# A change to a kernel

A Trainium2 kernel in Tile. Each change is traced through the code before it is run; then its result is given, and at the end why.

## The inputs

From the reference program:

~~~python
D_MODEL = 1024
BATCH = 1
SEQ = 2048
DEPTH = 1
N_META = 16
MIX_WIDTH = D_MODEL
POOL_WIDTH = MIX_WIDTH // 2
POOL_WINDOWS = (2, 4, 8, 16)
POOL_GROUPS = len(POOL_WINDOWS)
POOL_GROUP_DIM = POOL_WIDTH // POOL_GROUPS
ATTN_WIDTH = MIX_WIDTH - POOL_WIDTH
N_HEADS = 4
V_DIM = ATTN_WIDTH // N_HEADS
QK_DIM = V_DIM // 2
QK_COLS = N_HEADS * 2 * QK_DIM
IN_COLS = POOL_WIDTH + 2 * QK_COLS + ATTN_WIDTH
D_FF = 2816
CONV_WIDTH = 3
Q_BLOCK = 128
EPS = 1e-6
kernel_name = "hymba_pool_diffattn_convglu"
_drawn_inputs = setup_inputs
def setup_inputs(seed: int = 0) -> dict:
    key = jax.random.key(seed)
    ks = jax.random.split(key, 20)
    f32 = jnp.float32
    nrm = lambda k, shape, s: (jax.random.normal(k, shape, f32) * s)
    Dp = DEPTH
    return {
        "x": nrm(ks[0], (BATCH, SEQ, D_MODEL), 1.0),
        "meta_tokens": nrm(ks[1], (N_META, D_MODEL), 1.0),
        "norm_mix_g": 1.0 + nrm(ks[2], (Dp, D_MODEL), 0.02),
        "w_in": nrm(ks[3], (Dp, D_MODEL, IN_COLS), D_MODEL ** -0.5),
        "w_pool": nrm(ks[4], (Dp, POOL_GROUPS, POOL_GROUP_DIM, POOL_GROUP_DIM), POOL_GROUP_DIM ** -0.5),
        "b_pool": nrm(ks[5], (Dp, POOL_GROUPS, POOL_GROUP_DIM), 0.02),
        "pool_scale": 1.0 + nrm(ks[6], (Dp, POOL_WIDTH), 0.05),
        "q_norm_g": 1.0 + nrm(ks[7], (Dp, QK_DIM), 0.02),
        "k_norm_g": 1.0 + nrm(ks[8], (Dp, QK_DIM), 0.02),
        "lambda_q1": nrm(ks[9], (Dp, QK_DIM), 0.1),
        "lambda_k1": nrm(ks[10], (Dp, QK_DIM), 0.1),
        "lambda_q2": nrm(ks[11], (Dp, QK_DIM), 0.1),
        "lambda_k2": nrm(ks[12], (Dp, QK_DIM), 0.1),
        "subln_g": 1.0 + nrm(ks[13], (Dp, V_DIM), 0.02),
        "w_out": nrm(ks[14], (Dp, MIX_WIDTH, D_MODEL), MIX_WIDTH ** -0.5),
        "norm_ffn_g": 1.0 + nrm(ks[15], (Dp, D_MODEL), 0.02),
        "w_up": nrm(ks[16], (Dp, D_MODEL, 2 * D_FF), D_MODEL ** -0.5),
        "conv_w": nrm(ks[17], (Dp, CONV_WIDTH, 2 * D_FF), 0.3) + jnp.array([0.0, 0.0, 1.0], f32)[None, :, None],
        "conv_b": nrm(ks[18], (Dp, 2 * D_FF), 0.02),
        "w_down": nrm(ks[19], (Dp, D_FF, D_MODEL), D_FF ** -0.5),
    }
def setup_inputs(seed=0):
    import zlib
    import numpy as np
    out = dict(_drawn_inputs(seed))
    spreads = {}
    factors = {'b_pool': 4.328,
     'q_norm_g': 5.251,
     'k_norm_g': 5.686,
     'lambda_q1': 7.69,
     'lambda_k1': 8.0,
     'subln_g': 5.651,
     'norm_ffn_g': 3.887,
     'conv_b': 4.372,
     'pool_scale': 4.313,
     'lambda_q2': 8.0,
     'lambda_k2': 8.0}
    for name, (base, spread) in spreads.items():
        noise = np.random.default_rng([zlib.crc32(name.encode()), seed]).standard_normal(out[name].shape)
        drawn = base * np.exp(spread * noise) if base else spread * noise
        out[name] = __import__('jax').numpy.asarray(drawn.astype(out[name].dtype))
    for name, factor in factors.items():
        out[name] = (out[name] * factor).astype(out[name].dtype)
    return out
~~~

## The kernel

This version passes the check below.

~~~python
from contextlib import ExitStack
import concourse.bass as bass
import concourse.tile as tile
from concourse import mybir
from concourse.masks import make_identity
from concourse._compat import with_exitstack
F32 = mybir.dt.float32
F32R = mybir.dt.float32r
BF16 = mybir.dt.bfloat16
AF = mybir.ActivationFunctionType
ALU = mybir.AluOpType
AX = mybir.AxisListType
PSUM = bass.MemoryType.PSUM
P = 128
D = 1024
KC = D // P
NX = 2048
NM = 16
L = NX + NM
NB = NX // P
H = 4
DH = 64
FF = 2816
NF = FF // P
EPS = 1e-6
WINDOWS = (2, 4, 8, 16)
LAM_INIT = 0.2
NEG = -1.0e30
P1_BUFS = 4
P2_BUFS = 2
AT_BUFS = 3
PV_LAG = 1
LEAD = 0.85
LEAD3 = 0.9
GROUPS = (0, 1, 2, 3)
@with_exitstack
def layer_kernel(
    ctx: ExitStack,
    tc: tile.TileContext,
    x, meta, norm_mix_g, w_in, w_pool, b_pool, pool_scale, q_norm_g, k_norm_g,
    lq1, lk1, lq2, lk2, subln_g, w_out, norm_ffn_g, w_up, conv_w, conv_b, w_down, out,
):
    nc = tc.nc
    nc.scalar.preload_act_table_set("natural_log_exp_and_others")
    x2 = x[0]
    out2 = out[0]
    nT_d = tc.dram_tile([2, KC, P, L], F32, name="nT_d")
    qk_d = [tc.dram_tile([2, 2, P, L], F32, name=f"qk_d{h}") for h in range(H)]
    v_d = [tc.dram_tile([L, 2, P], F32, name=f"v_d{h}") for h in range(H)]
    mix_d = tc.dram_tile([2, 2, 4, P, L], F32, name="mix_d")
    n2_d = tc.dram_tile([KC, P, L], F32, name="n2_d")
    h1_d = tc.dram_tile([L, D], F32, name="h1_d")
    h2_d = tc.dram_tile([NX, D], F32, name="h2_d")
    const = ctx.enter_context(tc.tile_pool(name="const", bufs=1))
    ident = const.tile([P, P], F32, name="ident")
    make_identity(nc, ident)
    ident_bf = const.tile([P, P], BF16, name="ident_bf")
    nc.vector.tensor_copy(ident_bf, ident)
    mask_f = const.tile([P, P], F32, name="mask_f")
    nc.gpsimd.memset(mask_f, 0.0)
    nc.gpsimd.affine_select(
        out=mask_f, in_=mask_f, pattern=[[-1, P]], compare_op=ALU.is_ge,
        fill=NEG, base=0, channel_multiplier=1,
    )
    mask_bf = const.tile([P, P], BF16, name="mask_bf")
    nc.vector.tensor_copy(mask_bf, mask_f)
    ones_m = const.tile([P, P], F32, name="ones_m")
    nc.vector.memset(ones_m, 1.0 / P)
    eps_t = const.tile([P, 1], F32, name="eps_t")
    nc.vector.memset(eps_t, EPS)
    qgain = const.tile([P, 1], F32, name="qgain")
    kgain = const.tile([P, 1], F32, name="kgain")
    for c in range(2):
        nc.sync.dma_start(qgain[c * DH:(c + 1) * DH, :], q_norm_g.rearrange("o d -> d o"))
        nc.sync.dma_start(kgain[c * DH:(c + 1) * DH, :], k_norm_g.rearrange("o d -> d o"))
    nc.vector.tensor_scalar(qgain, qgain, DH ** -0.5, None, ALU.mult)
    sub_g = const.tile([P, 1], F32, name="sub_g")
    nc.sync.dma_start(sub_g, subln_g.rearrange("o d -> d o"))
    nc.vector.tensor_scalar(sub_g, sub_g, 1.0 - LAM_INIT, None, ALU.mult)
    bp = const.tile([P, 4], F32, name="bp")
    nc.sync.dma_start(bp, b_pool[0].rearrange("g p -> p g"))
    psc = const.tile([P, 4], F32, name="psc")
    nc.sync.dma_start(psc, pool_scale[0].rearrange("(g p) -> p g", p=P))
    lamv = const.tile([P, 4, DH], F32, name="lamv")
    for i, t in enumerate((lq1, lk1, lq2, lk2)):
        nc.sync.dma_start(lamv[:, i, :], t[0].partition_broadcast(P))
    lamp = const.tile([P, 2, DH], F32, name="lamp")
    nc.vector.tensor_tensor(lamp, lamv[:, 0::2, :], lamv[:, 1::2, :], ALU.mult)
    lams = const.tile([P, 2], F32, name="lams")
    nc.vector.tensor_reduce(lams, lamp, AX.X, ALU.add)
    nc.scalar.activation(lams, lams, AF.Exp)
    lamrow = const.tile([P, 2], F32, name="lamrow")
    nc.vector.memset(lamrow[:, 0:1], 1.0)
    nc.vector.tensor_tensor(lamrow[:, 1:2], lams[:, 1:2], lams[:, 0:1], ALU.subtract)
    nc.vector.tensor_scalar(lamrow[:, 1:2], lamrow[:, 1:2], LAM_INIT, None, ALU.subtract)
    def rsqrt_small(pool, ms, shape, tag):
        rows = ms.shape[0]
        ln = pool.tile(shape, F32, name=f"{tag}_ln")[:rows]
        y = pool.tile(shape, F32, name=f"{tag}_y")[:rows]
        t = pool.tile(shape, F32, name=f"{tag}_t")[:rows]
        r = pool.tile(shape, F32, name=f"{tag}_r")[:rows]
        nc.scalar.activation(ln, ms, AF.Ln)
        nc.scalar.activation(y, ln, AF.Exp, scale=-0.5)
        nc.vector.scalar_tensor_tensor(t, y, -0.5, y, ALU.mult, ALU.mult)
        nc.vector.tensor_tensor(t, t, ms, ALU.mult)
        nc.vector.scalar_tensor_tensor(r, t, 1.5, y, ALU.add, ALU.mult)
        return r
    def rms_rows(pool, h, T, tag):
        ss = pool.tile([P, 1], F32, name=f"{tag}_ss")[:T]
        junk = pool.tile([P, D], BF16, name=f"{tag}_junk", bufs=1)[:T]
        nc.scalar.activation(junk, h, AF.Square, accum_out=ss)
        nc.vector.tensor_scalar(ss, ss, 1.0 / D, EPS, ALU.mult, ALU.add)
        return rsqrt_small(pool, ss, [P, 1], tag)
    def split(src, hi, lo):
        nc.scalar.copy(hi, src)
        nc.vector.tensor_tensor(lo, src, hi.bitcast(F32), ALU.subtract)
    def transpose_split(ps_pool, n, T, hi, lo):
        for half in range(2):
            pt = ps_pool.tile([P, 4, P], F32, name="pt")
            for j in range(4):
                kc = half * 4 + j
                nc.tensor.transpose(pt[:, j, :T], n[:T, kc * P:(kc + 1) * P], ident[:T, :T])
            split(pt[:, :, :T], hi[:, half * 4:half * 4 + 4, :T], lo[:, half * 4:half * 4 + 4, :T])
    def mm3(ps, pairs):
        n = len(pairs)
        for i, (a_hi, a_lo, b_hi, b_lo) in enumerate(pairs):
            nc.tensor.matmul(ps, a_hi, b_hi, start=(i == 0), stop=False)
            nc.tensor.matmul(ps, a_hi, b_lo, start=False, stop=False)
            nc.tensor.matmul(ps, a_lo, b_hi, start=False, stop=(i == n - 1))
    LEFT = dict(side="left", reuse_waits="tile")
    RIGHT = dict(side="right", reuse_waits="tile")
    kv = [tc.alloc_tile_pool(name="kv0", bufs=1, **RIGHT), None]
    wip = tc.alloc_tile_pool(name="wip", bufs=1, **RIGHT)
    inp = tc.alloc_tile_pool(name="inp", bufs=2, **RIGHT)
    nrm = tc.alloc_tile_pool(name="nrm", bufs=2, **RIGHT)
    sml = ctx.enter_context(tc.tile_pool(name="sml", bufs=3, **LEFT))
    def load_w(h):
        whi, wlo = [], []
        src = w_in[0, :, 512:2048].rearrange("k (a c) -> k a c", a=3)[:, :, h * P:(h + 1) * P]
        for kc in range(KC):
            raw = wip.tile([P, 3 * P], F32, name="wraw", bufs=2)
            hi = wip.tile([P, 3 * P], F32R, name=f"whi{kc}")
            lo = wip.tile([P, 3 * P], F32R, name=f"wlo{kc}")
            nc.sync.dma_start(raw.rearrange("p (a c) -> p a c", a=3), src[kc * P:(kc + 1) * P])
            split(raw, hi, lo)
            whi.append(hi)
            wlo.append(lo)
        return whi, wlo
    def block(b):
        return (NM, 0) if b < 0 else (P, NM + b * P)
    def norm_block(b, ptr, g_row):
        T, pos = block(b)
        h = nrm.tile([P, D], F32, name="h", bufs=3)
        nc.sync.dma_start(h[:T], meta if b < 0 else x2[b * P:(b + 1) * P, :])
        r = rms_rows(nrm, h[:T], T, "n1")
        n = nrm.tile([P, D], F32, name="n")
        nc.vector.scalar_tensor_tensor(n[:T], h[:T], r, g_row[:T], ALU.mult, ALU.mult)
        if b % 2:
            nT = inp.tile([P, 2, KC, P], F32R, name="nT")
        else:
            nT = nrm.tile([P, 2, KC, P], F32R, name="nTa")
        transpose_split(ptr, n, T, nT[:, 0], nT[:, 1])
        nc.sync.dma_start(
            nT_d[:, :, :, pos:pos + T].rearrange("a k p t -> p (a k) t"),
            nT[:, :, :, :T].rearrange("p a k t -> p (a k) t").bitcast(F32))
        return nT
    def qkv_block(h, b, nT, whi, wlo, ppm, ptr):
        T, pos = block(b)
        ps = ppm.tile([P, 512], F32, name="pm")
        mm3(ps[:T, :3 * P], [(nT[:, 0, kc, :T], nT[:, 1, kc, :T], whi[kc], wlo[kc]) for kc in range(KC)])
        sq = inp.tile([P, 2 * P], F32, name="sq", bufs=1)
        nc.scalar.activation(sq[:T], ps[:T, :2 * P], AF.Square)
        ss = sml.tile([P, 4], F32, name="ssq")[:T]
        nc.vector.tensor_reduce(ss, sq[:T].rearrange("p (a d) -> p a d", d=DH), AX.X, ALU.add)
        nc.vector.tensor_scalar(ss, ss, 1.0 / DH, EPS, ALU.mult, ALU.add)
        vt = inp.tile([P, 2, P], F32R, name="vt")
        split(ps[:T, 2 * P:3 * P], vt[:T, 0], vt[:T, 1])
        nc.sync.dma_start(v_d[h][pos:pos + T], vt[:T].bitcast(F32))
        r2 = rsqrt_small(sml, ss, [P, 4], "qk")
        qn = inp.tile([P, 2 * P], F32, name="qn")
        nc.vector.tensor_tensor(
            qn[:T].rearrange("p (a d) -> p a d", d=DH),
            ps[:T, :2 * P].rearrange("p (a d) -> p a d", d=DH),
            r2.unsqueeze(2).broadcast_to([T, 4, DH]),
            ALU.mult,
        )
        return qn
    def qk_store(h, b, qn, ptr):
        T, pos = block(b)
        pt = ptr.tile([P, 4, P], F32, name="pt")
        qT = inp.tile([P, 2, 2, P], F32R, name="qT")
        for g, gain in enumerate((qgain, kgain)):
            nc.tensor.transpose(pt[:, g, :T], qn[:T, g * P:(g + 1) * P], ident[:T, :T])
            nc.scalar.activation(qT[:, 0, g, :T], pt[:, g, :T], AF.Copy, scale=gain)
            nc.vector.scalar_tensor_tensor(
                qT[:, 1, g, :T], pt[:, g, :T], gain, qT[:, 0, g, :T].bitcast(F32),
                ALU.mult, ALU.subtract,
            )
        nc.sync.dma_start(
            qk_d[h][:, :, :, pos:pos + T].rearrange("a s p t -> p (a s) t"),
            qT[:, :, :, :T].rearrange("p a s t -> p (a s) t").bitcast(F32),
        )
    def alloc_kv(h):
        pool = kv[h % 2]
        ks = pool.tile([P, 2, L], F32R, name=f"ks{h % 2}")
        vs = pool.tile([P, NB, 2, P], F32R, name=f"vs{h % 2}")
        vm = pool.tile([NM, 2, P], F32R, name=f"vm{h % 2}")
        return ks, vs, vm
    def load_kv(h, part, tiles):
        ks, vs, vm = tiles
        t0, t1 = (0 if part == 0 else NM + part * 512), NM + (part + 1) * 512
        for a in range(2):
            nc.sync.dma_start(
                ks[a * DH:(a + 1) * DH, :, t0:t1].bitcast(F32),
                qk_d[h][a, 1, :, t0:t1].rearrange("(c d) t -> d c t", c=2),
            )
        if part == 0:
            nc.sync.dma_start(vm.bitcast(F32), v_d[h][0:NM])
        nc.sync.dma_start(
            vs[:, 4 * part:4 * part + 4].bitcast(F32),
            v_d[h][NM + part * 512:t1].rearrange("(b p) a e -> p b a e", p=P))
    class Mixer:
        def __init__(self, pool, groups, width, eng):
            self.pool, self.groups, self.width, self.G = pool, groups, NM + width, len(groups)
            self.eng = eng
            n, g0 = self.G, groups[0]
            self.whi, self.wlo = [], []
            for kc in range(KC):
                raw = pool.tile([P, n * P], F32, name="uraw")
                nc.sync.dma_start(raw, w_in[0, kc * P:(kc + 1) * P, g0 * P:(g0 + n) * P])
                hi = pool.tile([P, n * P], F32R, name=f"uhi{kc}", bufs=1)
                lo = pool.tile([P, n * P], F32R, name=f"ulo{kc}", bufs=1)
                split(raw, hi, lo)
                self.whi.append(hi)
                self.wlo.append(lo)
            praw = pool.tile([P, n, P], F32, name="praw", bufs=1)
            nc.sync.dma_start(praw, w_pool[0, g0:g0 + n].rearrange("g c d -> c g d"))
            self.phi = pool.tile([P, n, P], F32R, name="phi", bufs=1)
            self.plo = pool.tile([P, n, P], F32R, name="plo", bufs=1)
            split(praw, self.phi, self.plo)
            self.cnt = pool.tile([P, n, NM], F32, name="cnt", bufs=1)
            for t in range(NM):
                nc.gpsimd.memset(self.cnt[:, :, t:t + 1], 1.0 / (t + 1))
            for i, g in enumerate(groups):
                nc.gpsimd.memset(self.cnt[:, i, WINDOWS[g] - 1:], 1.0 / WINDOWS[g])
        def next_tile(self, prev, end):
            uT = self.pool.tile([P, self.G, self.width], F32, name="uT")
            if prev is None:
                nc.gpsimd.memset(uT[:, :, 0:NM], 0.0)
            else:
                nc.gpsimd.tensor_copy(uT[:, :, 0:NM], prev[:, :, end - NM:end])
            return uT
        def pool_block(self, first, i, uT, n, p0, ppm):
            g = self.groups[i]
            w = WINDOWS[g]
            end = NM + n
            s = uT[:, i]
            step = 1
            while step < w:
                s2 = self.pool.tile([P, self.width], F32, name="ps")
                self.eng.tensor_tensor(
                    s2[:, 2 * step - 1:end], s[:, 2 * step - 1:end], s[:, step - 1:end - step], ALU.add)
                s = s2
                step *= 2
            yield
            d = self.pool.tile([P, self.width], F32, name="pd")
            nc.vector.scalar_tensor_tensor(
                d[:, NM:end], s[:, NM:end], 1.0 / w, uT[:, i, NM:end], ALU.mult, ALU.subtract)
            if first:
                nc.vector.tensor_tensor(d[:, NM:2 * NM], s[:, NM:2 * NM], self.cnt[:, i], ALU.mult)
                nc.vector.tensor_tensor(d[:, NM:2 * NM], d[:, NM:2 * NM], uT[:, i, NM:2 * NM], ALU.subtract)
            dhl = self.pool.tile([P, 2, self.width], F32R, name="pdhl")
            nc.scalar.copy(dhl[:, 0, NM:end], d[:, NM:end])
            self.eng.tensor_tensor(dhl[:, 1, NM:end], d[:, NM:end], dhl[:, 0, NM:end].bitcast(F32), ALU.subtract)
            yield
            ps = ppm.tile([P, 512], F32, name="pm")[:, :n]
            mm3(ps, [(self.phi[:, i], self.plo[:, i], dhl[:, 0, NM:end], dhl[:, 1, NM:end])])
            y = self.pool.tile([P, self.width], F32, name="py")[:, :n]
            nc.vector.tensor_scalar(y, ps, bp[:, g:g + 1], psc[:, g:g + 1], ALU.add, ALU.mult)
            yh = self.pool.tile([P, 2, self.width], F32R, name="pyh")[:, :, :n]
            nc.scalar.copy(yh[:, 0], y)
            yield
            self.eng.tensor_tensor(yh[:, 1], y, yh[:, 0].bitcast(F32), ALU.subtract)
            nc.sync.dma_start(
                mix_d[0, :, g, :, p0:p0 + n].rearrange("a p t -> p a t"), yh.bitcast(F32))
    upl = tc.alloc_tile_pool(name="upl", bufs=2, **RIGHT)
    GT = 2 * P
    with tc.tile_pool(name="apm", bufs=4, space=PSUM, reuse_waits="tile") as ppm, \
            tc.tile_pool(name="aptr", bufs=4, space=PSUM, reuse_waits="tile") as ptr:
        g_row = nrm.tile([P, D], F32, name="g_row", bufs=1)
        nc.sync.dma_start(g_row, norm_mix_g[0].partition_broadcast(P))
        nTs = [norm_block(-1, ptr, g_row)]
        wcur = load_w(0)
        nTs.append(norm_block(0, ptr, g_row))
        mixer = Mixer(upl, GROUPS, NM + GT, nc.vector)
        NA = len(GROUPS)
        def u_block(b, nT):
            T, pos = block(b)
            ps = ppm.tile([P, 512], F32, name="pm")[:, :NA * P]
            mm3(ps[:T], [
                (nT[:, 0, kc, :T], nT[:, 1, kc, :T], mixer.whi[kc], mixer.wlo[kc]) for kc in range(KC)])
            un = upl.tile([P, NA * P], F32, name="un")
            nc.scalar.copy(un[:T], ps[:T])
            return un
        def u_transpose(b, un, uT):
            T, pos = block(b)
            pt = ptr.tile([P, 4, P], F32, name="pt")[:, :NA]
            for g in range(NA):
                nc.tensor.transpose(pt[:, g, :T], un[:T, g * P:(g + 1) * P], ident[:T, :T])
            off = NM if b < 0 else NM + (NM if b < 2 else 0) + (b % 2) * P
            nc.scalar.copy(uT[:, :, off:off + T], pt[:, :, :T])
        kv0 = alloc_kv(0)
        last = None
        uT = None
        todo = []
        def advance(n):
            for t in list(todo[:n]):
                if next(t, 0) == 0:
                    todo.remove(t)
        for b in range(-1, NB):
            nT = nTs.pop(0)
            qn = qkv_block(0, b, nT, *wcur, ppm, ptr)
            if b + 2 < NB:
                nTs.append(norm_block(b + 2, ptr, g_row))
            advance(4)
            un = u_block(b, nT)
            if last is not None:
                qk_store(0, *last, ptr)
            if b % 4 == 0 and b > 0:
                load_kv(0, b // 4 - 1, kv0)
            last = (b, qn)
            if b < 0 or (b % 2 == 0 and b > 0):
                uT = mixer.next_tile(uT, NM + GT + (NM if b == 2 else 0))
            advance(4)
            u_transpose(b, un, uT)
            if b >= 0 and b % 2 == 1:
                first = b == 1
                p0 = 0 if first else NM + (b - 1) * P
                for i in range(NA):
                    todo.append(mixer.pool_block(first, i, uT, GT + (NM if first else 0), p0, ppm))
        qk_store(0, *last, ptr)
        load_kv(0, 3, kv0)
        while todo:
            advance(4)
        wcur = load_w(1)
    upl.release()
    nrm.release()
    kv[1] = tc.alloc_tile_pool(name="kv1", bufs=1, **LEFT)
    ap = tc.alloc_tile_pool(name="ap", bufs=2, **LEFT)
    ptr = tc.alloc_tile_pool(name="aptr2", bufs=2, space=PSUM, reuse_waits="tile")
    ppm = tc.alloc_tile_pool(name="apm2", bufs=2, space=PSUM, reuse_waits="tile")
    pps = tc.alloc_tile_pool(name="aps", bufs=3, space=PSUM, reuse_waits="tile")
    ppo = tc.alloc_tile_pool(name="apo", bufs=1, space=PSUM, reuse_waits="tile")
    QP = 2 * P
    def subln(o_ps, N, stores):
        o = ap.tile([P, QP], F32, name="o")[:, :N]
        nc.scalar.copy(o, o_ps)
        sq = ap.tile([P, QP], F32, name="osq", bufs=1)[:, :N]
        nc.scalar.activation(sq, o, AF.Square)
        ms = ptr.tile([P, 512], F32, name="pt")[:, :N]
        nc.tensor.matmul(ms, ones_m, sq, start=True, stop=True)
        y = ap.tile([P, QP], F32, name="oy", bufs=1)[:, :N]
        t = ap.tile([P, QP], F32, name="osq", bufs=1)[:, :N]
        nc.scalar.activation(y, ms, AF.Ln, bias=eps_t)
        nc.scalar.activation(y, y, AF.Exp, scale=-0.5)
        nc.gpsimd.tensor_tensor(t, y, y, ALU.mult)
        nc.vector.scalar_tensor_tensor(t, ms, EPS, t, ALU.add, ALU.mult)
        nc.gpsimd.tensor_scalar(t, t, -0.5, 1.5, ALU.mult, ALU.add)
        nc.gpsimd.tensor_tensor(y, y, t, ALU.mult)
        nc.vector.scalar_tensor_tensor(o, o, sub_g, y, ALU.mult, ALU.mult)
        oh = ap.tile([P, 2, QP], F32R, name="oh")
        nc.scalar.copy(oh[:, 0, :N], o)
        nc.gpsimd.tensor_tensor(oh[:, 1, :N], o, oh[:, 0, :N].bitcast(F32), ALU.subtract)
        for dst, sl in stores:
            nc.sync.dma_start(dst, oh[:, :, sl].bitcast(F32))
    def load_q(h, n):
        qs = ap.tile([P, 2, 2, QP], F32R, name="qs")
        p0 = NM + n * QP
        for r in range(2):
            for a in range(2):
                nc.sync.dma_start(
                    qs[r * DH:(r + 1) * DH, :, a, :].bitcast(F32),
                    qk_d[h][a, 0, :, p0:p0 + QP].rearrange("(c d) t -> d c t", c=2),
                )
        return qs
    def scores(qs, n, ks, res):
        for ib in range(2):
            i = n * 2 + ib
            U = 1 + 8 * (i + 1)
            npc = -(-U // 32)
            cuts = [16 * (U * a // npc) for a in range(npc + 1)]
            nm = sml.tile([P, 2, 5], F32, name="nm")[:, :, :npc]
            ls = sml.tile([P, 2, 5], F32, name="ls")[:, :, :npc]
            pt = [ap.tile([P, L], F32, name="p1", bufs=P1_BUFS), ap.tile([P, L], F32, name="p2", bufs=P2_BUFS)]
            for c in range(2):
                for ch in range(npc):
                    k0, k1 = cuts[ch:ch + 2]
                    s_ps = pps.tile([P, 512], F32, name="s_ps")
                    src = s_ps[:, :k1 - k0]
                    diag = ch == npc - 1
                    for a in range(2):
                        nc.tensor.matmul(
                            src, qs[:, c, a, ib * P:(ib + 1) * P], ks[:, c, k0:k1],
                            start=(a == 0), stop=(a == 1 and not diag))
                    if diag:
                        nc.tensor.matmul(
                            s_ps[:, k1 - k0 - P:k1 - k0], ident_bf, mask_bf, start=False, stop=True)
                    nc.vector.tensor_reduce(nm[:, c, ch:ch + 1], src, AX.X, ALU.max, negate=True)
                    nc.scalar.activation(
                        pt[c][:, k0:k1], src, AF.Exp, bias=nm[:, c, ch:ch + 1],
                        accum_out=ls[:, c, ch:ch + 1])
                    yield 0.85e-3 * (k1 - k0)
            rr = sml.tile([P, 2], F32, name="rr")
            if npc == 1:
                nc.vector.reciprocal(rr, ls[:, :, 0])
                nc.vector.tensor_tensor(rr, rr, lamrow, ALU.mult)
                fac = rr.unsqueeze(2)
            else:
                mn = sml.tile([P, 2], F32, name="mn")
                nc.vector.tensor_reduce(mn, nm, AX.X, ALU.min)
                fac = sml.tile([P, 2, 5], F32, name="fac")[:, :, :npc]
                nc.vector.tensor_tensor(
                    fac, mn.unsqueeze(2).broadcast_to([P, 2, npc]), nm, ALU.subtract)
                nc.scalar.activation(fac, fac, AF.Exp)
                nc.vector.tensor_tensor(ls, fac, ls, ALU.mult)
                nc.vector.tensor_reduce(rr, ls, AX.X, ALU.add)
                nc.vector.reciprocal(rr, rr)
                nc.vector.tensor_tensor(rr, rr, lamrow, ALU.mult)
                nc.vector.tensor_tensor(fac, fac, rr.unsqueeze(2).broadcast_to([P, 2, npc]), ALU.mult)
            for ch in range(npc):
                k0, k1 = cuts[ch:ch + 2]
                a1 = pt[0][:, k0:k1]
                nc.scalar.activation(a1, a1, AF.Copy, scale=fac[:, 0, ch:ch + 1])
                nc.vector.scalar_tensor_tensor(
                    a1, pt[1][:, k0:k1], fac[:, 1, ch:ch + 1], a1, ALU.mult, ALU.add)
            res.append(pt[0])
    def values(h, n, a, vs, vm):
        o_ps = ppo.tile([P, 512], F32, name="o_ps")[:, :QP]
        def pv(vhi, vlo, at, q0, first, last):
            dst = o_ps[:, q0:]
            nc.tensor.matmul(dst, vhi, at[0], start=first, stop=False)
            nc.tensor.matmul(dst, vhi, at[1], start=False, stop=False)
            nc.tensor.matmul(dst, vlo, at[0], start=False, stop=last)
        pt = ptr.tile([P, 512], F32, name="pt")
        for ib in range(2):
            nc.tensor.transpose(pt[:NM, ib * P:(ib + 1) * P], a[ib][:, 0:NM], ident)
        atm = ap.tile([P, 2, 512], F32R, name="at", bufs=AT_BUFS)[:NM, :, :QP]
        split(pt[:NM, :QP], atm[:, 0], atm[:, 1])
        pv(vm[:, 0], vm[:, 1], (atm[:, 0], atm[:, 1]), 0, True, False)
        late = []
        def products(m, at):
            for jj in range(2):
                j = 2 * m + jj
                q0 = 0 if m < n or jj == 0 else P
                sl = slice(jj * QP, (jj + 1) * QP - q0)
                pv(vs[:, j, 0], vs[:, j, 1], (at[:, 0, sl], at[:, 1, sl]), q0, False,
                   m == n and jj == 1)
        for m in range(n + 1):
            pt = ptr.tile([P, 512], F32, name="pt")
            width = 512 if m < n else 3 * P
            for jj in range(2):
                j = 2 * m + jj
                for ib in range(2):
                    if j > 2 * n + ib:
                        continue
                    off = jj * QP + (ib if m < n or jj == 0 else 0) * P
                    nc.tensor.transpose(
                        pt[:, off:off + P], a[ib][:, NM + j * P:NM + (j + 1) * P], ident)
            at = ap.tile([P, 2, 512], F32R, name="at", bufs=AT_BUFS)
            split(pt[:, :width], at[:, 0, :width], at[:, 1, :width])
            late.append((m, at))
            if len(late) > PV_LAG:
                products(*late.pop(0))
            yield 1.1
        for m, at in late:
            products(m, at)
        p0 = NM + n * QP
        subln(o_ps, QP, [
            (mix_d[1, :, h, :, p0:p0 + QP].rearrange("a p t -> p a t"), slice(0, QP))])
    NP = NB // 2
    SC = [0.85e-3 * sum(2 * (NM + P * (2 * n + ib + 1)) for ib in range(2)) for n in range(NP)]
    VL = [1.1 * (n + 1) for n in range(NP)]
    HEAD = sum(SC) + sum(VL)
    def weave(first, first_total, second, second_total):
        done_a = done_b = 0.0
        a_live = b_live = True
        while a_live or b_live:
            if a_live and (not b_live or done_a <= done_b):
                w = next(first, None)
                a_live = w is not None
                done_a += (w or 0) / first_total
            else:
                w = next(second, None)
                b_live = w is not None
                done_b += (w or 0) / second_total
            if w is not None:
                yield w
    carry = []
    def attend(h, ks, vs, vm):
        qs = load_q(h, 0)
        for n in range(NP):
            nxt = load_q(h, n + 1) if n + 1 < NP else None
            a = []
            sc = scores(qs, n, ks, a)
            if carry:
                va, tot = carry.pop()
                yield from weave(sc, SC[n], va, tot)
            else:
                yield from sc
            carry.append((values(h, n, a, vs, vm), VL[n]))
            qs = nxt
            if n == 0:
                yield None
    def project(h, out):
        whi, wlo = wcur
        tiles = alloc_kv(h)
        last = None
        for b in range(-1, NB):
            T, pos = block(b)
            nT = inp.tile([P, 2, KC, P], F32R, name="nT")
            nc.sync.dma_start(
                nT[:, :, :, :T].rearrange("p a k t -> p (a k) t").bitcast(F32),
                nT_d[:, :, :, pos:pos + T].rearrange("a k p t -> p (a k) t"))
            qn = qkv_block(h, b, nT, whi, wlo, ppm, ptr)
            if last is not None:
                qk_store(h, *last, ptr)
            if b % 4 == 0 and b > 0:
                load_kv(h, b // 4 - 1, tiles)
            last = (b, qn)
            yield 1
        qk_store(h, *last, ptr)
        load_kv(h, 3, tiles)
        out.append(tiles)
        if h + 1 < H:
            out.append(load_w(h + 1))
    def meta_queries(op):
        km = op.tile([P, H, 2, NM], F32R, name="km", bufs=1)
        qm = op.tile([P, H, 2, 2, NM], F32R, name="qm", bufs=1)
        vm_all = op.tile([NM, 2, H, P], F32R, name="vm_all", bufs=1)
        for h in range(H):
            nc.sync.dma_start(vm_all[:, :, h, :].bitcast(F32), v_d[h][0:NM])
            for r in range(2):
                rows = slice(r * DH, (r + 1) * DH)
                nc.sync.dma_start(
                    km[rows, h].bitcast(F32), qk_d[h][r, 1, :, 0:NM].rearrange("(c d) t -> d c t", c=2))
                for a in range(2):
                    nc.sync.dma_start(
                        qm[rows, h, :, a, :].bitcast(F32),
                        qk_d[h][a, 0, :, 0:NM].rearrange("(c d) t -> d c t", c=2))
        sm_ps = pps.tile([P, 512], F32, name="s_ps")
        for h in range(H):
            for c in range(2):
                dst = sm_ps[:NM, (2 * h + c) * NM:(2 * h + c + 1) * NM]
                nc.tensor.matmul(dst, qm[:, h, c, 0], km[:, h, c], start=True, stop=False)
                nc.tensor.matmul(dst, qm[:, h, c, 1], km[:, h, c], start=False, stop=True)
        s8v = op.tile([NM, 8, NM], F32, name="s8v", bufs=1)
        nc.vector.tensor_tensor(
            s8v, sm_ps[:NM, 0:128].rearrange("p (a t) -> p a t", t=NM),
            mask_f[:NM, 0:NM].unsqueeze(1).broadcast_to([NM, 8, NM]), ALU.add)
        sm_m = op.tile([NM, 8], F32, name="sm_m", bufs=1)
        nc.vector.tensor_reduce(sm_m, s8v, AX.X, ALU.max)
        nc.vector.tensor_tensor(s8v, s8v, sm_m.unsqueeze(2).broadcast_to([NM, 8, NM]), ALU.subtract)
        nc.scalar.activation(s8v, s8v, AF.Exp)
        nc.vector.tensor_reduce(sm_m, s8v, AX.X, ALU.add)
        nc.vector.reciprocal(sm_m, sm_m)
        nc.vector.tensor_tensor(
            sm_m.rearrange("p (h c) -> p h c", c=2), sm_m.rearrange("p (h c) -> p h c", c=2),
            lamrow[:NM].unsqueeze(1).broadcast_to([NM, H, 2]), ALU.mult)
        nc.vector.tensor_tensor(s8v, s8v, sm_m.unsqueeze(2).broadcast_to([NM, 8, NM]), ALU.mult)
        am = op.tile([NM, H, NM], F32, name="am", bufs=1)
        s8p = s8v.rearrange("p (h c) t -> p h c t", c=2)
        nc.vector.tensor_tensor(am, s8p[:, :, 0], s8p[:, :, 1], ALU.add)
        pt = ptr.tile([P, 512], F32, name="pt")
        for h in range(H):
            nc.tensor.transpose(pt[:NM, h * NM:(h + 1) * NM], am[:, h], ident[:NM, :NM])
        amh = op.tile([NM, 2, H, NM], F32R, name="amh", bufs=1)
        split(pt[:NM, 0:H * NM].rearrange("p (h t) -> p h t", t=NM), amh[:, 0], amh[:, 1])
        om_ps = ptr.tile([P, 512], F32, name="pt")
        for h in range(H):
            mm3(om_ps[:, h * NM:(h + 1) * NM], [
                (vm_all[:, 0, h], vm_all[:, 1, h], amh[:, 0, h], amh[:, 1, h])
            ])
        subln(om_ps[:, :H * NM], H * NM, [
            (mix_d[1, :, h, :, 0:NM].rearrange("a p t -> p a t"), slice(h * NM, (h + 1) * NM))
            for h in range(H)
        ])
    def drive(main, main_total, side, side_total, lead):
        done_m = done_s = 0.0
        live = side is not None
        for w in main:
            done_m += (w or 0) / main_total
            while live and done_s * lead <= done_m:
                w = next(side, None)
                live = w is not None
                done_s += (w or 0) / side_total
        while live:
            live = next(side, None) is not None
    cur = kv0
    for h in range(H):
        if h < H - 1:
            nxt = []
            drive(attend(h, *cur), HEAD, project(h + 1, nxt), NB + 1, LEAD)
            cur = nxt[0]
            wcur = nxt[-1]
        else:
            main = attend(h, *cur)
            while next(main) is not None:
                pass
            inp.release()
            wip.release()
            kv[0].release()
            mqp = tc.alloc_tile_pool(name="mqp", bufs=1, **RIGHT)
            meta_queries(mqp)
            mqp.release()
            owp = tc.alloc_tile_pool(name="owp", bufs=1, **RIGHT)
            osp = tc.alloc_tile_pool(name="osp", bufs=2, **RIGHT)
            ohi = [owp.tile([P, D], F32R, name=f"ohi{kc}") for kc in range(KC)]
            olo = [owp.tile([P, D], F32R, name=f"olo{kc}") for kc in range(KC)]
            def out_weights(kc):
                for hf in range(2):
                    cs = slice(hf * 512, (hf + 1) * 512)
                    raw = osp.tile([P, 512], F32, name="oraw")
                    nc.sync.dma_start(raw, w_out[0, kc * P:(kc + 1) * P, cs])
                    split(raw, ohi[kc][:, cs], olo[kc][:, cs])
            def out_half(b, k0, base):
                T, pos = block(b)
                mt = osp.tile([P, 2, 4, P], F32R, name="mt")
                nc.sync.dma_start(
                    mt[:, :, :, :T].rearrange("p a k t -> p (a k) t").bitcast(F32),
                    mix_d[k0 // 4, :, :, :, pos:pos + T].rearrange("a k p t -> p (a k) t"))
                xt = osp.tile([P, D], F32, name="xt", bufs=3)
                nc.sync.dma_start(xt[:T], base)
                for hf in range(2):
                    cs = slice(hf * 512, (hf + 1) * 512)
                    ps = ppm.tile([P, 512], F32, name="pm")[:T]
                    mm3(ps, [
                        (mt[:, 0, k, :T], mt[:, 1, k, :T], ohi[k0 + k][:, cs], olo[k0 + k][:, cs])
                        for k in range(4)])
                    nc.vector.tensor_tensor(xt[:T, cs], ps, xt[:T, cs], ALU.add)
                return xt
            def out_first():
                for kc in range(4):
                    out_weights(kc)
                for b in range(-1, NB):
                    T, pos = block(b)
                    xt = out_half(b, 0, meta if b < 0 else x2[b * P:(b + 1) * P, :])
                    nc.sync.dma_start(h1_d[pos:pos + T, :], xt[:T])
                    if b >= NB - 8 and b % 2 == 0:
                        out_weights(4 + (b - NB + 8) // 2)
                    yield 1
            drive(main, HEAD, out_first(), NB + 1, LEAD3)
    for va, _ in carry:
        for _ in va:
            pass
    ppo.release()
    pps.release()
    ap.release()
    kv[1].release()
    NBK = 3
    TB = 342
    NIN = NBK * TB + 2
    TOK = 1024
    GD = 2
    fnp = tc.alloc_tile_pool(name="fnp", bufs=1, **LEFT)
    uwp = tc.alloc_tile_pool(name="uwp", bufs=2, **LEFT)
    def load_up(ch):
        raw = uwp.tile([P, KC, P], F32, name="uraw")
        nc.sync.dma_start(
            raw, w_up[0, :, ch * P:(ch + 1) * P].rearrange("(k p) f -> p k f", p=P))
        wh = uwp.tile([P, KC, P], F32R, name="uwh")
        wl = uwp.tile([P, KC, P], F32R, name="uwl")
        split(raw, wh, wl)
        return wh, wl
    fnT = [fnp.tile([P, 2, 4, NIN], F32R, name=f"fnT{q}") for q in range(2)]
    with tc.tile_pool(name="os", bufs=2, **LEFT) as sp:
        g_row = sp.tile([P, D], F32, name="g2_row", bufs=1)
        nc.sync.dma_start(g_row, norm_ffn_g[0].partition_broadcast(P))
        def out_block(b):
            T, pos = block(b)
            xt = out_half(b, 4, h1_d[pos:pos + T, :])
            if b >= 0:
                nc.sync.dma_start(h2_d[b * P:(b + 1) * P, :], xt)
            r = rms_rows(sml, xt[:T], T, "n2")
            nc.vector.scalar_tensor_tensor(xt[:T], xt[:T], r, g_row[:T], ALU.mult, ALU.mult)
            return xt
        def out_finish(b, n):
            T, pos = block(b)
            if b >= 7:
                n2T = sp.tile([P, KC, P], F32, name="n2T")
            for q in range(2):
                pt = ptr.tile([P, 512], F32, name="pt").rearrange("p (j t) -> p j t", t=P)
                for j in range(4):
                    kc = q * 4 + j
                    nc.tensor.transpose(pt[:, j, :T], n[:T, kc * P:(kc + 1) * P], ident[:T, :T])
                if b < 8:
                    t0 = max(0, pos - (NM - 4))
                    src = pt[:, :, T - 4:T] if b < 0 else pt
                    cols = slice(t0, t0 + (4 if b < 0 else T))
                    split(src, fnT[q][:, 0, :, cols], fnT[q][:, 1, :, cols])
                if b >= 7:
                    nc.scalar.copy(n2T[:, q * 4:q * 4 + 4], pt)
            if b >= 7:
                nc.sync.dma_start(n2_d[:, :, pos:pos + T].rearrange("k p t -> p k t"), n2T)
        last = None
        for b in range(-1, NB):
            n = out_block(b)
            if last is not None:
                out_finish(*last)
            last = (b, n)
        out_finish(*last)
        up0 = [load_up(0), load_up(NF)]
    ppm.release()
    ptr.release()
    osp.release()
    owp.release()
    with tc.tile_pool(name="fc", bufs=1, **RIGHT) as cp, \
            tc.tile_pool(name="fw", bufs=2, **RIGHT) as wp, \
            tc.tile_pool(name="fs", bufs=1, **RIGHT) as sp, \
            tc.tile_pool(name="fg", bufs=3, **RIGHT) as gp, \
            tc.tile_pool(name="fpu", bufs=2, space=PSUM, reuse_waits="tile") as ppu, \
            tc.tile_pool(name="fpd", bufs=2, space=PSUM, reuse_waits="tile") as ppd:
        craw = cp.tile([2 * NF, 4, P], F32, name="craw")
        for t in range(3):
            nc.sync.dma_start(craw[:, t, :], conv_w[0, t].rearrange("(c p) -> c p", p=P))
        nc.sync.dma_start(craw[:, 3, :], conv_b[0].rearrange("(c p) -> c p", p=P))
        cw = cp.tile([P, 4, 2 * NF], F32, name="cw")
        pt = ppd.tile([P, 512], F32, name="pd")
        for t in range(4):
            nc.tensor.transpose(pt[:, t * P:t * P + 2 * NF], craw[:, t, :], ident[:2 * NF, :2 * NF])
        nc.vector.tensor_copy(cw, pt.rearrange("p (t c) -> p t c", t=4)[:, :, :2 * NF])
        for half in range(2):
            if half == 1:
                fnT = [fnp.tile([P, 2, 4, NIN], F32R, name=f"fnT{q}") for q in range(2)]
                c0 = NM - 4 + TOK
                for kc in range(KC):
                    for c in range(0, NIN, NIN // 2):
                        cs = slice(c, c + NIN // 2)
                        raw = cp.tile([P, NIN // 2], F32, name="nraw", bufs=2)
                        nc.sync.dma_start(raw, n2_d[kc, :, c0 + c:c0 + c + NIN // 2])
                        split(raw, fnT[kc // 4][:, 0, kc % 4, cs], fnT[kc // 4][:, 1, kc % 4, cs])
            acc = [cp.tile([P, D], F32, name=f"acc{b}") for b in range(8)]
            for b in range(8):
                nc.sync.dma_start(acc[b], h2_d[half * TOK + b * P:half * TOK + (b + 1) * P, :])
            def up(j):
                cc = []
                for part in range(2):
                    ch = part * NF + j
                    wh, wl = up0.pop(0) if up0 else load_up(ch)
                    ps = ppu.tile([P, NBK, 512], F32, name="pu")
                    for kc in range(KC):
                        for wt, a in ((wh, 0), (wh, 1), (wl, 0)):
                            for bk in range(NBK):
                                nc.tensor.matmul(
                                    ps[:, bk, :TB + 2], wt[:, kc], fnT[kc // 4][:, a, kc % 4, bk * TB:bk * TB + TB + 2],
                                    start=(kc == 0 and a == 0 and wt is wh),
                                    stop=(kc == KC - 1 and wt is wl))
                    c = sp.tile([P, NBK, TB], F32, name=f"c{part}", bufs=2)
                    nc.scalar.activation(
                        c, ps[:, :, 2:TB + 2], AF.Identity, bias=cw[:, 3, ch:ch + 1], scale=cw[:, 2, ch:ch + 1])
                    for t in (1, 0):
                        nc.vector.scalar_tensor_tensor(
                            c, ps[:, :, t:TB + t], cw[:, t, ch:ch + 1], c, ALU.mult, ALU.add)
                    cc.append(c)
                nc.scalar.activation(cc[0], cc[0], AF.Silu)
                nc.vector.tensor_tensor(cc[0], cc[0], cc[1], ALU.mult)
                g = gp.tile([P, 2, NBK, TB], F32R, name="g")
                split(cc[0], g[:, 0], g[:, 1])
                raw = wp.tile([P, D], F32, name="draw")
                nc.sync.dma_start(raw, w_down[0, j * P:(j + 1) * P, :])
                dh = wp.tile([P, D], F32R, name="dwh", bufs=3)
                dl = wp.tile([P, D], F32R, name="dwl", bufs=3)
                split(raw, dh, dl)
                return g.rearrange("p a b t -> p a (b t)"), dh, dl
            def down(grp, end=False):
                for b in range(8):
                    tk = slice(2 + b * P, 2 + (b + 1) * P)
                    for hf in range(2):
                        cs = slice(hf * 512, (hf + 1) * 512)
                        ps = ppd.tile([P, 512], F32, name="pd")
                        mm3(ps, [(g[:, 0, tk], g[:, 1, tk], dh[:, cs], dl[:, cs]) for g, dh, dl in grp])
                        nc.vector.tensor_tensor(acc[b][:, cs], ps, acc[b][:, cs], ALU.add)
                        if end:
                            r0 = half * TOK + b * P
                            nc.sync.dma_start(out2[r0:r0 + P, cs], acc[b][:, cs])
            grp = []
            for j in range(NF):
                grp.append(up(j))
                if len(grp) == 2 and j < 2:
                    down(grp[:1])
                    grp = grp[1:]
                if len(grp) == GD + 1:
                    down(grp[:GD])
                    grp = grp[GD:]
            down(grp, True)
    uwp.release()
    fnp.release()
_INS = ['x', 'meta_tokens', 'norm_mix_g', 'w_in', 'w_pool', 'b_pool', 'pool_scale', 'q_norm_g', 'k_norm_g',
        'lambda_q1', 'lambda_k1', 'lambda_q2', 'lambda_k2', 'subln_g', 'w_out', 'norm_ffn_g',
        'w_up', 'conv_w', 'conv_b', 'w_down']
_OUTS = [((1, 2048, 1024), 'float32')]
def kernel(**inputs):
    import numpy as _np
    import concourse.bacc as _bacc
    import concourse.tile as _tile
    from concourse import mybir as _mybir
    from concourse.bass_utils import run_bass_kernel_spmd as _run
    nc = _bacc.Bacc("TRN2", target_bir_lowering=False, num_devices=1)
    arrays, args = {}, []
    for name in _INS:
        a = _np.ascontiguousarray(inputs[name])
        arrays[f"in_{name}_dram"] = a
        args.append(nc.dram_tensor(f"in_{name}_dram", a.shape, _mybir.dt.from_np(a.dtype), kind="ExternalInput").ap())
    for i, (shape, dtype) in enumerate(_OUTS):
        dt = _mybir.dt.from_np(_np.dtype(dtype))
        args.append(nc.dram_tensor(f"out_{i}_dram", shape, dt, kind="ExternalOutput").ap())
    with _tile.TileContext(nc) as tc:
        layer_kernel(tc, *args)
    r = _run(nc, [arrays], core_ids=[0])
    return r.results[0]["out_0_dram"]
~~~

## The check

Each version is built for the chip and then run in the instruction-level simulator with its race detector on. The run must end, and the outputs must be finite and agree with the reference within bounds. A version can fail by a data race, a semaphore race, a deadlock, NaN or inf, wrong values, a read of memory that it has not written, or a refusal by the build. The simulator fills memory that was never written with NaN and refuses most reads of bytes that still belong to an earlier tile. Tile gives a tile its slot at its first write; tiles of one tag take their slots in the order in which the code first writes them, while other ready work may be reordered; a deadlock over slots is found when the kernel is built.

## Change 1, to the kernel above

~~~diff
--- before.py
+++ after.py
@@ -31,6 +31,7 @@
 AT_BUFS = 3
 PV_LAG = 1
 LEAD = 0.85
+LEAD2 = 0.85
 LEAD3 = 0.9
 GROUPS = (0, 1, 2, 3)
 @with_exitstack
@@ -314,15 +315,15 @@
         uT = None
         todo = []
         def advance(n):
-            for t in list(todo[:n]):
-                if next(t, 0) == 0:
-                    todo.remove(t)
+            for t in todo[:n]:
+                for _ in t:
+                    pass
+            del todo[:n]
         for b in range(-1, NB):
             nT = nTs.pop(0)
             qn = qkv_block(0, b, nT, *wcur, ppm, ptr)
             if b + 2 < NB:
                 nTs.append(norm_block(b + 2, ptr, g_row))
-            advance(4)
             un = u_block(b, nT)
             if last is not None:
                 qk_store(0, *last, ptr)
@@ -331,7 +332,7 @@
             last = (b, qn)
             if b < 0 or (b % 2 == 0 and b > 0):
                 uT = mixer.next_tile(uT, NM + GT + (NM if b == 2 else 0))
-            advance(4)
+            advance(2)
             u_transpose(b, un, uT)
             if b >= 0 and b % 2 == 1:
                 first = b == 1
@@ -536,9 +537,7 @@
     def meta_queries(op):
         km = op.tile([P, H, 2, NM], F32R, name="km", bufs=1)
         qm = op.tile([P, H, 2, 2, NM], F32R, name="qm", bufs=1)
-        vm_all = op.tile([NM, 2, H, P], F32R, name="vm_all", bufs=1)
         for h in range(H):
-            nc.sync.dma_start(vm_all[:, :, h, :].bitcast(F32), v_d[h][0:NM])
             for r in range(2):
                 rows = slice(r * DH, (r + 1) * DH)
                 nc.sync.dma_start(
@@ -577,8 +576,10 @@
         split(pt[:NM, 0:H * NM].rearrange("p (h t) -> p h t", t=NM), amh[:, 0], amh[:, 1])
         om_ps = ptr.tile([P, 512], F32, name="pt")
         for h in range(H):
+            vm = op.tile([NM, 2, P], F32R, name="vm", bufs=2)
+            nc.sync.dma_start(vm.bitcast(F32), v_d[h][0:NM])
             mm3(om_ps[:, h * NM:(h + 1) * NM], [
-                (vm_all[:, 0, h], vm_all[:, 1, h], amh[:, 0, h], amh[:, 1, h])
+                (vm[:, 0], vm[:, 1], amh[:, 0, h], amh[:, 1, h])
             ])
         subln(om_ps[:, :H * NM], H * NM, [
             (mix_d[1, :, h, :, 0:NM].rearrange("a p t -> p a t"), slice(h * NM, (h + 1) * NM))
@@ -595,33 +596,47 @@
                 done_s += (w or 0) / side_total
         while live:
             live = next(side, None) is not None
+    def out_weights(kc):
+        for hf in range(2):
+            cs = slice(hf * 512, (hf + 1) * 512)
+            raw = owp.tile([P, 512], F32, name="oraw", bufs=2)
+            nc.sync.dma_start(raw, w_out[0, kc * P:(kc + 1) * P, cs])
+            split(raw, ohi[kc][:, cs], olo[kc][:, cs])
+    def last_project(out):
+        nonlocal owp
+        yield from project(H - 1, out)
+        inp.release()
+        wip.release()
+        owp = tc.alloc_tile_pool(name="owp", bufs=1, **RIGHT)
+        ohi.extend(owp.tile([P, D], F32R, name=f"ohi{kc}") for kc in range(4))
+        olo.extend(owp.tile([P, D], F32R, name=f"olo{kc}") for kc in range(4))
+        for kc in range(4):
+            out_weights(kc)
+            yield 0.25
+    owp = None
+    ohi, olo = [], []
     cur = kv0
     for h in range(H):
         if h < H - 1:
             nxt = []
-            drive(attend(h, *cur), HEAD, project(h + 1, nxt), NB + 1, LEAD)
+            if h < H - 2:
+                drive(attend(h, *cur), HEAD, project(h + 1, nxt), NB + 1, LEAD)
+                wcur = nxt[-1]
+            else:
+                drive(attend(h, *cur), HEAD, last_project(nxt), NB + 2, LEAD2)
             cur = nxt[0]
-            wcur = nxt[-1]
         else:
             main = attend(h, *cur)
             while next(main) is not None:
                 pass
-            inp.release()
-            wip.release()
-            kv[0].release()
+            osp = tc.alloc_tile_pool(name="osp", bufs=2, **RIGHT)
             mqp = tc.alloc_tile_pool(name="mqp", bufs=1, **RIGHT)
             meta_queries(mqp)
             mqp.release()
-            owp = tc.alloc_tile_pool(name="owp", bufs=1, **RIGHT)
-            osp = tc.alloc_tile_pool(name="osp", bufs=2, **RIGHT)
-            ohi = [owp.tile([P, D], F32R, name=f"ohi{kc}") for kc in range(KC)]
-            olo = [owp.tile([P, D], F32R, name=f"olo{kc}") for kc in range(KC)]
-            def out_weights(kc):
-                for hf in range(2):
-                    cs = slice(hf * 512, (hf + 1) * 512)
-                    raw = osp.tile([P, 512], F32, name="oraw")
-                    nc.sync.dma_start(raw, w_out[0, kc * P:(kc + 1) * P, cs])
-                    split(raw, ohi[kc][:, cs], olo[kc][:, cs])
+            tail = alloc_kv(0)
+            for t, lst in ((tail[0].rearrange("p c t -> p (c t)"), ohi),
+                           (tail[1].rearrange("p b a e -> p (b a e)"), olo)):
+                lst.extend(t[:, i * D:(i + 1) * D] for i in range(4))
             def out_half(b, k0, base):
                 T, pos = block(b)
                 mt = osp.tile([P, 2, 4, P], F32R, name="mt")
@@ -639,8 +654,6 @@
                     nc.vector.tensor_tensor(xt[:T, cs], ps, xt[:T, cs], ALU.add)
                 return xt
             def out_first():
-                for kc in range(4):
-                    out_weights(kc)
                 for b in range(-1, NB):
                     T, pos = block(b)
                     xt = out_half(b, 0, meta if b < 0 else x2[b * P:(b + 1) * P, :])
@@ -713,6 +726,7 @@
     ptr.release()
     osp.release()
     owp.release()
+    kv[0].release()
     with tc.tile_pool(name="fc", bufs=1, **RIGHT) as cp, \
             tc.tile_pool(name="fw", bufs=2, **RIGHT) as wp, \
             tc.tile_pool(name="fs", bufs=1, **RIGHT) as sp, \
~~~

### Trace

1. Hunks, in order.
 - `LEAD2 = 0.85`: a new constant.
 - `advance`: it now runs each of the first n generators to its end and deletes it. One call goes and the other becomes `advance(2)`. Tags touched: `ps`, `pd`, `pdhl`, `py`, `pyh`, `uT`, `pm`.
 - `meta_queries`: `vm_all` [16,2,4,128] becomes a per-head `vm` [16,2,128] with bufs=2 in `mqp`.
 - `out_weights` moves outward and takes `oraw` from `owp`. `last_project` releases `inp` and `wip`, opens `owp` with four `ohi` and four `olo`, and fills them.
 - The head loop: h=2 drives `last_project`; h=3 opens `osp` before `mqp`, keeps `kv[0]`, and makes `alloc_kv(0)` again as `tail`, cut into `ohi[4..7]` and `olo[4..7]`.
 - `out_first` no longer loads kc 0 to 3.
 - `kv[0].release()` moves after `owp.release()`.

2. The mixer. At b=1, four generators enter `todo`. At b=2, `next_tile` makes the second `uT`, then `advance(2)` finishes groups 0 and 1. At b=3, `advance(2)` finishes groups 2 and 3, and then the next four are pushed. At b=4 the third `uT` takes the first one's slot; every reader of the first (the four pool blocks, and the copy in the b=2 `next_tile`) was already issued. At b=15 the last four are pushed, and `while todo: advance(4)` ends them. For w=16, four `ps` tiles pass through two slots, each reading only its predecessor. One generator at a time holds fewer slots than four interleaved ones, so this closes.

3. Does the per-head `vm` read written data? `nc.sync.dma_start(vm.bitcast(F32), v_d[h][0:NM])` fills all 16 rows and both halves before `mm3`. Rows 0..15 of `v_d[h]` were stored by `qkv_block(h, -1, ...)`. Head 2 takes the slot of head 0, whose three matmuls come earlier in program order. Tile supplies that wait.

4. Names. `nonlocal owp` binds to `owp = None` in `layer_kernel`. `ohi, olo = [], []` are set before the loop. At h=1, `wcur = nxt[-1]` is `load_w(3)`. At h=2, `project(3)` appends only the tiles, so `cur = nxt[0]` is right and `nxt[-1]` is not used. `drive` drains its side generator, so all four `out_weights` calls run. The total is 17 + 4×0.25 = 18 = NB + 2.

5. Pool order on the right side: kv0, wip, inp. `inp.release()` and `wip.release()` follow the last `load_kv(3, 3, ...)`. Then come owp, osp and mqp. At the end osp, owp, kv0 come off in stack order, before `fc` opens. The order holds.

6. Is kv0 still read when `tail` is written? Head 2 uses kv[0], head 3 uses kv[1]. The values of head 2, n=7 sit in `carry`. Attend(3) weaves them at n=0 before `yield None`. So all readers of `ks0` and `vs0` are issued before `alloc_kv(0)`. First writes of the new tiles come at b=8 in `out_first` with kc=4; then b=10, 12, 14 give kc 5, 6, 7. `out_half(b, 4, ...)` reads only after that loop.

7. Shapes of the slices: `ks0` flattens to 2×2064 = 4128 elements, `vs0` to 16×2×128 = 4096. Four slices of 1024 need 4096 in each. Both are F32R on 128 partitions, so matmul operands and the bitcast in `split` are as before. The new `vm0` is never written and never read.

8. Space. Does the new stack fit while `mqp` is open? Bytes per partition on the right:
 - kv0: 16512 + 16384 + 1024 = 33920.
 - owp: 8×4096 + 2×2048 = 36864.
 - osp: `mt` 2×4096 + `xt` 3×4096 = 20480.
 - mqp: `km` 512, `qm` 1024, `vm` 2×1024, `s8v` 512, `sm_m` 32, `am` 256, `amh` 512 = 4896.
 Right side: 96160.

9. Left side at the same point.
 - kv1: 33920.
 - ap: `p1` 4×8256 = 33024, `p2` 16512, `o` 2048, `osq` 1024, `oy` 1024, `oh` 4096, `qs` 8192, `at` 12288; sum 78208.
 - const: `ident` 512, `ident_bf` 256, `mask_f` 512, `mask_bf` 256, `ones_m` 512, `lamv` 1024, `lamp` 512 = 3584, with small tiles about 3650 unpadded.
 - sml: `n2_junk` 2048; `ssq` and four `qk_` tags 240; `nm`, `ls`, `fac` 360; `rr`, `mn` 48; five `n2_` tags 60; sum about 2756.
 Left side with const: about 118534. Both sides: about 214694. With tiles rounded up to 32 bytes, const is 3840 and sml 3776, and the total is 215904.

10. Against what limit? The Trainium skill's page SBUF — State Buffer gives 224 KiB active less a 16 KiB descriptor scratch, about 208 KiB, or 212992 bytes. The new peak is over by about 1700 unpadded and 2900 padded. Is the count sound? The passing code's largest phases, with padding: FFN is fnp 65792 + uwp 24576 + fc 39632 + fw 32768 + fs 16416 + fg 24624 + 7616 = 211424; the first phase is about 210800; head 3 with owp 65536 and osp 24576 gives 209856. All are below 212992, so the count agrees with a passing build.

11. Could the peak be smaller than summed? The old code opened `mqp` after `kv[0].release()` and released it before `owp`. Now `mqp` lies on kv0, owp and osp, while `ap` and `kv1` stay open until after `carry` is drained. Without `mqp` the padded total is 211008, which fits; with it, it does not. `n2_junk` is first written later, but `sml` lies beneath `kv1` on the left and cannot grow after it. If `sml` were counted only with tags used so far, 2048 or more would drop out and the sum would be at the edge; the lines do not show how the builder sizes that pool.

12. The FFN phase after `kv[0].release()` is unchanged in size. The out phase is 91264 on the right and fits.

13. Weighing: order, dependencies, names and slices close. The single finding is the stack kv0 + owp + osp + mqp against kv1 + ap, above the 208 KiB by a margin below 3 KiB. It would be met when the pools are placed, before any simulation. The forecast is a refusal for lack of SBUF; the doubt is the exact usable figure and pool sizing.

Verdict before the run: the build refuses it (chance of passing: 37 in 100).

### Result

The version was refused by the build.

~~~text
ValueError: Not enough space for pool "mqp" with 4.78125 kb per partition, max_allocated=0 in MemoryType.SB. There was 1.78125 kb per partition left
  Pool allocated at kernel.py:633
  line 831, in kernel: layer_kernel(tc, *args)
~~~

## Trying a fix

Step 8 of the trace counts `mqp` at 4896 bytes, which is the message's 4.78125 kb, and steps 10 and 11 forecast this refusal. With 1.78125 kb left, the stack lacks 3072 bytes. A repair must keep `mqp` and `osp` from being open together; neither needs the other.

~~~diff
--- before.py
+++ after.py
@@ -630,8 +630,8 @@
             while next(main) is not None:
                 pass
-            osp = tc.alloc_tile_pool(name="osp", bufs=2, **RIGHT)
             mqp = tc.alloc_tile_pool(name="mqp", bufs=1, **RIGHT)
             meta_queries(mqp)
             mqp.release()
+            osp = tc.alloc_tile_pool(name="osp", bufs=2, **RIGHT)
             tail = alloc_kv(0)
             for t, lst in ((tail[0].rearrange("p c t -> p (c t)"), ohi),
~~~

`mqp` now stands on `kv0` and `owp` alone, with 20480 bytes of `osp` absent. Afterwards `osp` takes the same region, and the message itself shows that it fits with 1824 bytes over. Its tiles wait for the readers of the `mqp` tiles, all earlier in program order, so no cycle arises. Later phases are smaller or unchanged. The remaining risk is a fault hidden by the refusal, chiefly the reused `ks0` and `vs0` or the unwritten `vm0`. Chance of passing: 86 in 100.

The patched version passed the check.

The run confirms that `mqp` fits without `osp` beneath it, that `osp` fits afterwards, and that nothing the refusal hid fails the check; the patched version was not run on a chip. The patch cures the fault for the check. It gives up opening `osp` first, so loads into those of its tiles that lie on bytes of `mqp` now wait for the last use of the `mqp` tiles there. The try's "A repair must keep `mqp` and `osp` from being open together" is too strong: cutting `xt` to two buffers would free 4096 bytes, more than the missing 3072, with both pools open; that was not tried.

## Why change 1 failed

The rule is that of a stacked layout: at each pool opening, all pools still open on both sides must fit together with the new one. Here it comes from the build's own message. Before the change, `inp`, `wip` and `kv[0]` were released before `mqp` opened, and `mqp` was released before `owp` and `osp` opened, so the small pool never lay on top of the large ones.

On a chip. The build refuses this version, so no program exists and nothing reaches a chip.

The trace in hindsight. The forecast was right, and by the right cause: steps 8 to 10 decided it.

Step 10's "FFN is ... 211424", called "with padding", leaves three pools unpadded: `fc` is 39680, `fs` 16512 and `fg` 24672, giving 211616; it still fits.

Step 13's "a margin below 3 KiB" is false: the shortfall is exactly 3 KiB, where step 10 had about 2900 bytes. The difference of 160 bytes is not located by any printed line.

Step 11's open doubt, whether `sml` might be counted smaller, rested on unseen pool sizing; the refusal settles that the sum does not fit. The patched version passed, which bears out step 11's sum without `mqp` as one that fits.

To carry over. When a change keeps a pool open longer or opens one earlier in a stacked layout, add up both sides in bytes at each later pool opening, the small short-lived pool included.
